# A change to a kernel

A Trainium2 kernel in raw Bass. Each change is traced through the code before it is run; then its result is given, and at the end why.

## The inputs

From the reference program:

~~~python
D_MODEL = 1024
BATCH = 1
SEQ = 256
DEPTH = 1
NSA_HEADS = 8
NSA_KV_HEADS = 2
NSA_GROUP = NSA_HEADS // NSA_KV_HEADS
NSA_HEAD_DIM = 128
CMP_BLOCK = 32
CMP_STRIDE = 16
CMP_HIDDEN = 256
SEL_BLOCK = 64
SEL_TOPK = 16
WINDOW = 512
NSA_Q_BLOCK = 64
MLA_HEADS = 8
MLA_Q_RANK = 384
MLA_KV_RANK = 256
MLA_NOPE_DIM = 128
MLA_ROPE_DIM = 64
MLA_QK_DIM = MLA_NOPE_DIM + MLA_ROPE_DIM
MLA_V_DIM = 128
MLA_Q_BLOCK = 128
D_FF = 2816
CONV_WIDTH = 3
ROPE_THETA = 10000.0
NORM_EPS = 1e-6
NEG_INF = -1e30
SEL_FORCE = 1e9
W_NSA_Q = NSA_HEADS * NSA_HEAD_DIM
W_NSA_KV = NSA_KV_HEADS * NSA_HEAD_DIM
IN_SPLITS = (W_NSA_Q,
             W_NSA_KV, W_NSA_KV,
             W_NSA_KV, W_NSA_KV,
             W_NSA_KV, W_NSA_KV,
             3 * NSA_HEADS,
             MLA_Q_RANK, MLA_KV_RANK,
             MLA_ROPE_DIM,
             2 * D_MODEL)
IN_WIDTH = sum(IN_SPLITS)
IN_OFFSETS = tuple(int(v) for v in np.cumsum(IN_SPLITS)[:-1])
DEPTH_2 = 2
N_ODD = DEPTH_2 // 2
def setup_inputs(seed=0):
    out = dict(first_inputs(seed))
    for name, value in second_inputs(seed + 1).items():
        if name != "x":
            out[name + "_2"] = value
    return out
def setup_inputs(seed=0):
    import zlib
    import numpy as np
    out = dict(_drawn_inputs(seed))
    spreads = {}
    factors = {'attn_norm': 7.677,
     'nsa_q_norm': 8.0,
     'nsa_kc_norm': 8.0,
     'nsa_ks_norm': 8.0,
     'nsa_kw_norm': 8.0,
     'cmp_k_pe': 3.802,
     'mla_cq_norm': 8.0,
     'mla_ckv_norm': 8.0,
     'mla_q_norm': 8.0,
     'mla_k_norm': 8.0,
     'b_conv': 39.477,
     'b_pw1_2': 52.765,
     'ln_b_2': 121.58,
     'b_pw2_2': 71.248,
     'ffn_norm': 8.0,
     'cmp_v_pe': 2.955,
     'norm_mix_pre_2': 11.499,
     'norm_mix_post_2': 27.969,
     'norm_ffn_pre_2': 13.598,
     'norm_ffn_post_2': 27.461,
     'b_dw_2': 34.159,
     'ln_g_2': 40.904,
     'b_forget_2': 8.0}
    for name, (base, spread) in spreads.items():
        noise = np.random.default_rng([zlib.crc32(name.encode()), seed]).standard_normal(out[name].shape)
        drawn = base * np.exp(spread * noise) if base else spread * noise
        out[name] = __import__('jax').numpy.asarray(drawn.astype(out[name].dtype))
    for name, factor in factors.items():
        out[name] = (out[name] * factor).astype(out[name].dtype)
    return out
~~~

## The kernel

This version passes the check below. Parts that the changes do not touch are left out, as marked.

~~~python
import numpy as np
import concourse.bass as bass
from concourse import mybir
F32 = mybir.dt.float32
F32R = mybir.dt.float32r
ACT = mybir.ActivationFunctionType
ALU = mybir.AluOpType
AX = mybir.AxisListType.X
D, S = 1024, 256
NF = 22
NEG = -1e30
EPS = 1e-6
# ... lines 13 to 46 left out
CMP = ((("ck", 0),), (("ck", 1),), (("ck", 2),), (("ck", 3),), (("cv", 0), ("cv", 1)), (("cv", 2), ("cv", 3)))
# ... lines 48 to 91 left out
class Count:
# ... lines 93 to 96 left out
    bn_stats = bn_aggr = wait_ge = then_inc = _op
# ... lines 98 to 100 left out
    def take(self, reader):
        self.i = (self.i + 1) % len(self.bufs)
        old, self.free[self.i] = self.free[self.i], reader
        return self.bufs[self.i], old
# ... lines 105 to 110 left out
def build(nc, ins, out):
# ... lines 112 to 196 left out
    Cv = sb("Cv", [128, 2, 1024])
# ... lines 198 to 200 left out
    bst, lnp = sb("bst", [128, 2, 4, 6]), sb("lnp", [128, 2, 4])
# ... lines 202 to 204 left out
    banks = [nc.alloc_psum_tensor(f"ps{i}", [128, 512], F32) for i in range(8)]
    SB, TB, OB = banks[3:5], banks[5:7], banks[7]
# ... lines 207 to 240 left out
    dft_p, dft_y, dft_done, cv_set, bn_set = (sig(n) for n in ("dft_p", "dft_y", "dft_done", "cv_set", "bn_set"))
    ln_var, ln_rstd, ln_x0, ln_x1, ln_hi, ln_turn, ln_silu = (
        sig(n) for n in ("ln_var", "ln_rstd", "ln_x0", "ln_x1", "ln_hi", "ln_turn", "ln_silu"))
# ... lines 244 to 271 left out
        for half, (a, b) in enumerate(parts(key)[2]):
# ... lines 273 to 279 left out
        for half, (a, b) in enumerate(parts(key)[2]):
# ... lines 281 to 292 left out
    G, M = Ring(banks[0:3]), Ring(banks[3:7])
    where = Places(banks[0])
    bank7 = [()]
# ... lines 296 to 344 left out
    def spin_pe(pe, name, n):
        b, old = G.take(spun(name))
        if old:
            pe.wait_ge(*old)
        for _ in range(n):
            ins_ = pe.matmul(b[:, 0:256], cc("ident"), con[:, 0:256], start=True, stop=True)
        ins_.then_inc(spun.hit(name), 1)
# ... lines 352 to 357 left out
        buf, old = sq_ring.take(stat(st, p))
# ... lines 359 to 364 left out
    def stat_pe(pe, st, p, src, n, first, last, ready, reader=None):
        pe.wait_ge(*ready)
        if first and bank7[0]:
            pe.wait_ge(*bank7[0])
        for j in range(n):
            ins_ = pe.matmul(banks[7][:, 0:256], ones[:], src[:, j * 256:(j + 1) * 256], start=first and j == 0,
                             stop=last and j == n - 1)
        ins_.then_inc(stat.hit(st, p), 1)
        if last:
            bank7[0] = reader or rs_ln(st)
# ... lines 375 to 382 left out
        buf, old = tm_ring.take(reader)
        if old:
            dve.wait_ge(*old)
        where[key] = buf
# ... lines 387 to 391 left out
    def norm_hi(act, gen, k, to, add=None, used=()):
# ... lines 393 to 400 left out
    def norm_lo(dve, gen, k, to, add=None):
# ... lines 402 to 410 left out
    def ada_mm_pe(pe, u):
        b, old = G.take(ada_row(u))
# ... lines 413 to 425 left out
    def ada_turn_pe(pe, u):
        b, old = G.take(mod_set(u))
# ... lines 428 to 455 left out
    def ada_sums_pe(pe, u):
        b, old = G.take(mod_set(u))
# ... lines 458 to 481 left out
    def head_pe(pe):
# ... lines 483 to 491 left out
        b, old = G.take(z_copy("kc"))
# ... lines 493 to 503 left out
    def head_act(act):
# ... lines 505 to 507 left out
        for j in range(4):
            ada_row_act(act, j)
            if j == 0:
# ... lines 511 to 514 left out
                rstd(act, "x0", stat("x0", 3), D, banks[7][:, 0:256], rst[0])
# ... lines 516 to 561 left out
        buf, old = zt_ring.take(rope_set(name))
# ... lines 563 to 574 left out
        pm, old = M.take(rope_b(name))
# ... lines 576 to 588 left out
        buf, old = rst_ring.take(rope_set(name))
# ... lines 590 to 615 left out
    def cmp_pe(pe, nm, ui):
        kv = ("ck", "cv").index(nm)
        if ui == 0:
            pe.wait_ge(*bank7[0])
# ... lines 620 to 623 left out
        for j in range(8):
            jj = ui * 8 + j
            g = 32 * (jj % 4)
            ins_ = pe.matmul(banks[7][g:g + 32, 0:256], xb[kv][:, jj, :], raw_of(key)[:, j * 256:j * 256 + 256],
                             start=jj < 4, stop=jj >= 28, tile_position=(0, g))
        ins_.then_inc(unit.hit(*key), 1)
        if ui == 3:
            bank7[0] = cmp_row(kv)
    def cmp_row_act(act, kv):
        act.wait_ge(*unit(("ck1", "cv1")[kv], 3))
        act.activation(hrow[kv][:], banks[7][:, 0:256], ACT.Copy).then_inc(cmp_row.hit(kv), 1)
    def hidden_pe(pe, kv):
        b, old = M.take(cmp_hid(kv, 2))
# ... lines 637 to 655 left out
    def key_pe(pe):
        b, old = G.take(cmp_set("k"))
# ... lines 658 to 665 left out
        buf, old = sq_ring.take(ones_done("kcmp"))
# ... lines 667 to 672 left out
        sm, old = M.take(rs_ln("kcmp"))
# ... lines 674 to 679 left out
        buf, old = rst_ring.take(cmp_set("k"))
# ... lines 681 to 686 left out
    def value_pe(pe):
        b, old = G.take(cmp_set("v"))
# ... lines 689 to 702 left out
    def gemm_pe(pe, key, act, ready, reader, by_k=False, hook=None):
        b, old = G.take(reader)
        if old:
            pe.wait_ge(*old)
        where[key] = b
# ... lines 708 to 786 left out
    def latent_pe(pe):
        for i in range(3):
            gemm_pe(pe, ("win", 10 + i), H, held, ev_act("ck", i))
        for n, key, k0, m in (("vs", ("win", 8), 0, 3), ("vw", ("win", 9), 3, 2)):
            b, old = G.take(ev_act(n))
# ... lines 792 to 798 left out
        b, old = G.take(gt_exp())
# ... lines 800 to 803 left out
        pm, old = M.take(rope_b("kr"))
# ... lines 805 to 808 left out
        for i in range(3):
            for half in range(2):
                b, old = G.take(ev_act("uq", i, half))
# ... lines 812 to 825 left out
        for half in range(4):
            b, old = G.take(ev_act("ukv", 0, half))
# ... lines 828 to 840 left out
        for half in range(4):
            b, old = G.take(ev_act("ukv", 1, half))
# ... lines 843 to 850 left out
        sm, old = M.take(rs_ln(n, p))
# ... lines 852 to 861 left out
        buf, old = sq_ring.take(m_stat(n, p))
# ... lines 863 to 867 left out
        buf, old = rst_ring.take(m_rope(n, p))
# ... lines 869 to 876 left out
    def latent_act(act):
# ... lines 878 to 881 left out
        for n, key, dst, lat, k0, m in (("vs", ("win", 8), vs, cqn, 0, 3), ("vw", ("win", 9), vw, ckvn, 3, 2)):
# ... lines 883 to 889 left out
            rstd(act, n, stat(n, m - 1), 128 * m, banks[7][:, 0:256], buf, free=old)
# ... lines 891 to 904 left out
        for half in range(4):
# ... lines 906 to 918 left out
        for half in range(4):
# ... lines 920 to 960 left out
        for half in range(4):
# ... lines 962 to 966 left out
        for half in range(4):
# ... lines 968 to 1190 left out
    def attn_pe(pe):
# ... lines 1192 to 1208 left out
        jobs_pe(pe, NSA, soft, filled(gate_pe, pe, ada), no_prep, [cmp_w(0), free[1]], [free[2], free[3]], bank7)
# ... lines 1210 to 1257 left out
                    dve.tensor_scalar(bc[:], bc[:], 0.5, None, ALU.mult).then_inc(mod_set.hit("half"), 1)
# ... lines 1259 to 1332 left out
        buf, old = sq_ring.take(ss(st, t, cb))
# ... lines 1334 to 1434 left out
    def turnx_pe(pe, gen, src, ready, reader, spins):
        for t, k in [(0, k) for k in range(8)] + [(1, k) for k in range(4)]:
            if k == 0 and spins[t]:
                spin_pe(pe, (gen, t), spins[t])
# ... lines 1439 to 1446 left out
        spin_pe(pe, (gen, "spread"), spins[2])
# ... lines 1448 to 1473 left out
        b, old = M.take(rn_set(gen))
# ... lines 1475 to 1611 left out
    def fox_pe(pe, i, hook=None):
# ... lines 1613 to 1615 left out
        else:
            b, old = G.take(fox_reader(i))
# ... lines 1618 to 1681 left out
    def mask_pe(pe, h):
        if not 0 <= h < 8:
            return
        b, old = G.take(f_mask(h))
# ... lines 1686 to 1691 left out
    def mix0_pe(pe, hook):
        for i in range(6, 12):
# ... lines 1694 to 1696 left out
            if i == 8:
                b, old = G.take(f_lf("rn"))
# ... lines 1699 to 1702 left out
        b, old = M.take(f_lf(3))
# ... lines 1704 to 1710 left out
        b, old = M.take(f_one("row"))
# ... lines 1712 to 1727 left out
        jobs_pe(pe, FOX, soft_f, fill, lambda h: mask_pe(pe, h), [free[0], free[1]], [free[2], free[3]], bank7)
# ... lines 1729 to 1800 left out
            if n in SHORT_AT:
                short_dve(dve, SHORT_AT.index(n))
        jobs_dve(dve, FOX, soft_f, fill, lambda h: mask_dve(dve, h), done)
    def mix0_pool(pool):
        pool.wait_ge(*unit("down", 11))
        pool.memset(fk[:], 0.0).then_inc(zeroed.hit("fk"), 1)
        pool.memset(fv[:], 0.0).then_inc(zeroed.hit("fv"), 1)
    FD = dft[:, 0:768].rearrange("p (t m) -> p t m", t=2)
    FW = dft[0:31, 768:1152]
    GI = dft[:, 1152:1920].rearrange("p (m t) -> p m t", m=3)
    def taps_pe(pe, m, half):
        b, old = M.take(dft_ws(m, half))
        if old:
            pe.wait_ge(*old)
        where["taps", m, half] = b
        pe.matmul(b[:], FW[:, m * 128:(m + 1) * 128], wdw[:, half * 512:(half + 1) * 512], start=True, stop=True).then_inc(
            dft_w.hit(m, half), 1)
    def taps_act(act, m, half):
        b, cols = where["taps", m, half], slice(half * 512, half * 512 + 512)
        act.wait_ge(*dft_w(m, half))
        if m == 1:
            act.mul(Wn[:, cols], b[:], -1.0)
        act.activation((Wr, Wi, Wc)[m][:, cols], b[:], ACT.Copy).then_inc(dft_ws.hit(m, half), 1)
    def glu_turn_pe(pe, c):
        if c % 2 == 0:
            b, old = M.take(u_copy(c // 2))
            if old:
                pe.wait_ge(*old)
            where["ut", c // 2] = b
        b, x = where["ut", c // 2], where["tm", "glu", c]
        pe.wait_ge(*glu(c))
        for t in range(2):
            ins_ = pe.transpose(b[:, t * 256 + c % 2 * 128:t * 256 + c % 2 * 128 + 128], x[:, t * 128:(t + 1) * 128], cc("ident"))
        ins_.then_inc(u_turn.hit(c), 1)
    def turned_act(act, p):
        act.wait_ge(*u_turn(2 * p + 1))
        if p >= 2:
            act.wait_ge(*dft_u(p - 2))
        act.activation(ut[p % 2][:], v2(where["ut", p][:]), ACT.Copy).then_inc(u_copy.hit(p), 1)
    def forward_pe(pe, p):
        a, old = M.take(dft_p(p, "c"))
        if old:
            pe.wait_ge(*old)
        c, old = M.take(dft_p(p, "c"))
        if old:
            pe.wait_ge(*old)
        where["A", p], where["C", p] = a, c
        pe.wait_ge(*u_copy(p))
        for m in range(3):
            o = (a[:, 0:256], a[:, 256:512], c[:, 0:256])[m]
            for t in range(2):
                ins_ = pe.matmul(o, FD[:, t, m * 128:(m + 1) * 128], ut[p % 2][:, t, :], start=t == 0, stop=t == 1)
        ins_.then_inc(dft_u.hit(p), 1)
    def product_dve(dve, p):
        a, y, cols = v2(where["A", p][:]), Ya[p % 2], slice(p * 256, p * 256 + 256)
        dve.wait_ge(*dft_u(p))
        if p == 0:
            dve.wait_ge(*dft_ws(2, 1))
        if p >= 2:
            dve.wait_ge(*dft_done(p - 2))
        if p >= 1:
            dve.wait_ge(*dft_y(p - 1))
        dve.tensor_tensor(Yb[:, 0, :], a[:, 1, :], Wn[:, cols], ALU.mult)
        dve.tensor_tensor(Yb[:, 1, :], a[:, 0, :], Wi[:, cols], ALU.mult)
        dve.tensor_tensor(y[:], a, bc2(Wr[:, cols]), ALU.mult).then_inc(dft_p.hit(p, "a"), 1)
        if p == 0:
            dve.wait_ge(*bdw_in())
        dve.tensor_tensor(Yc[0:58, cols], where["C", p][0:58, 0:256], Wc[0:58, cols], ALU.mult).then_inc(dft_p.hit(p, "c"), 1)
        dve.wait_ge(*dft_p(p, "a"))
        dve.tensor_tensor(y[:], y[:], Yb[:], ALU.add).then_inc(dft_y.hit(p), 1)
    def inverse_pe(pe, p):
        b, old = M.take(cv_set(p))
        if old:
            pe.wait_ge(*old)
        where["cv", p] = b
        pe.wait_ge(*dft_y(p))
        ys = (Ya[p % 2][:, 0, :], Ya[p % 2][:, 1, :], Yc[:, p * 256:p * 256 + 256])
        for t in range(2):
            for m in range(3):
                ins_ = pe.matmul(b[:, t * 256:(t + 1) * 256], GI[:, m, t * 128:(t + 1) * 128], ys[m], start=m == 0, stop=m == 2)
# ... lines 1881 to 1894 stand in the diff
        pe.wait_ge(*ln_x0(p // 2))
        pe.wait_ge(*ln_x1(p // 2))
        for m in range(2):
            for t in range(2):
                ins_ = pe.transpose(b[:, m * 256 + t * 128:m * 256 + t * 128 + 128],
                                    Cv[:, t, p * 256 + m * 128:p * 256 + m * 128 + 128], cc("ident"))
        ins_.then_inc(ln_turn.hit(p), 1)
    def mix1_pe(pe, hook):
        pe.wait_ge(*dft_in(1))
        for c in range(8):
            gemm_pe(pe, ("pw1", c), H, normed("mix1") if c == 0 else held, u_rn("pw1", c, 0), by_k=c == 0, hook=hook if c == 0 else None)
            if c == 1:
                rn_pe(pe, "mix1")
            if c < 3:
                taps_pe(pe, c, 0)
                taps_pe(pe, c, 1)
            if c == 2:
                glu_turn_pe(pe, 0)
            if c > 1:
                glu_turn_pe(pe, c - 1)
            if c in (3, 5, 7):
                forward_pe(pe, (c - 3) // 2)
# ... lines 1917 to 1925 stand in the diff
            ln_turn_pe(pe, p)
    def sigmoid_act(act, c):
        buf, old = zt_ring.take(glu(c))
        act.wait_ge(*u_rn("pw1", c, 1))
        if old:
            act.wait_ge(*old)
        where["sig", c] = buf
        act.activation(buf[:, 0:256], where["zz", c][:, 256:512], ACT.Sigmoid, bias=pc("b_pw1", 2 * c + 1)).then_inc(
            ev_act.hit("sig", c), 1)
    def glu_dve(dve, c):
        x = temp(dve, ("tm", "glu", c), u_turn(c))
        zz, old = rst_ring.take(glu(c))
        where["zz", c] = zz
        if c == 0:
            dve.wait_ge(*rn_set("mix1"))
        if old:
            dve.wait_ge(*old)
        dve.wait_ge(*unit("pw1", c))
        for m in (1, 0):
            mc = slice(m * 256, m * 256 + 256)
            dve.tensor_tensor(zz[:, mc], where["pw1", c][:, mc], rn[:], ALU.mult).then_inc(u_rn.hit("pw1", c, m), 1)
        dve.wait_ge(*u_rn("pw1", c, 0))
        dve.wait_ge(*ev_act("sig", c))
        dve.scalar_tensor_tensor(out=x[:, 0:256], in0=zz[:, 0:256], scalar=pc("b_pw1", 2 * c),
                                 in1=where["sig", c][:, 0:256], op0=ALU.add, op1=ALU.mult).then_inc(glu.hit(c), 1)
    def mix1_act(act):
        spread_act(act, "mix1", lambda k: pc("mix_pre", 8 + k))
        for c in range(8):
            next_hi(act, ("pw1", c))
            if 0 < c < 4:
                taps_act(act, c - 1, 0)
                taps_act(act, c - 1, 1)
            if c in (3, 5, 7):
                turned_act(act, (c - 3) // 2)
            if c in (5, 7):
                conv_act(act, (c - 5) // 2)
            if c == 0:
                xroots_act(act, "g0", "mix1")
            else:
                if c == 1:
                    rn_act(act, "mix1", u_rn("f0", 21))
                    sigmoid_act(act, 0)
                sigmoid_act(act, c)
        turned_act(act, 3)
        act.activation(lnp[:, :, 3], epst[:, 0:2], ACT.Silu)
        conv_act(act, 2)
        conv_act(act, 3)
        act.wait_ge(*ln_var("t1"))
        for half in range(2):
            x = Cv[:, 1, half * 512:(half + 1) * 512]
            act.activation(x, x, ACT.Identity, bias=lnp[:, 1, 1:2], scale=lnp[:, 1, 0:1]).then_inc(ln_x1.hit(half), 1)
        for k in range(8):
            x = where["tm", "ln", k][:, 0:256]
            act.wait_ge(*ln_turn(k // 2))
            if k >= 4:
                act.wait_ge(*n_lo("ln", k - 4))
            act.activation(x, where["lnT", k // 2][:, k % 2 * 256:k % 2 * 256 + 256], ACT.Silu, bias=pc("ln_b", k),
                           scale=pc("ln_g", k)).then_inc(ln_silu.hit(k), 1)
            if k == 0:
                act.wait_ge(*unit("pw1", 7))
            if k % 2:
                act.wait_ge(*ln_silu(k))
                act.activation(H[0][:, k, :], x, ACT.Copy).then_inc(n_hi.hit("ln", k), 1)
    def mix1_dve(dve):
        spread_dve(dve, "mix1", lambda k: pc("mix_pre", 8 + k))
        for c in range(8):
            next_lo(dve, ("pw1", c))
            if c in (4, 6):
                product_dve(dve, (c - 4) // 2)
            if c in (5, 7):
                stats_dve(dve, (c - 5) // 2)
            if c == 1:
                glu_dve(dve, 0)
# ... lines 1999 to 2006 stand in the diff
            ins_ = dve.bn_aggr(lnp[:, t, 1:3], bst[:, t, :, :])
        ins_.then_inc(ln_var.hit("aggr"), 1)
        dve.wait_ge(*ln_var("aggr"))
        dve.tensor_scalar(lnp[:, :, 2], lnp[:, :, 2], 1e-5, None, ALU.add).then_inc(ln_var.hit("eps"), 1)
        dve.wait_ge(*ln_rstd())
        dve.scalar_tensor_tensor(out=lnp[:, :, 1], in0=lnp[:, :, 1], scalar=-1.0, in1=lnp[:, :, 0], op0=ALU.mult,
                                 op1=ALU.mult).then_inc(ln_var.hit("t1"), 1)
        dve.wait_ge(*ln_var("t1"))
        for half in range(2):
            x = Cv[:, 0, half * 512:(half + 1) * 512]
            dve.tensor_scalar(x, x, lnp[:, 0, 0:1], lnp[:, 0, 1:2], ALU.mult, ALU.add).then_inc(ln_x0.hit(half), 1)
        for k in range(8):
            x = temp(dve, ("tm", "ln", k), n_lo("ln", k))
            dve.wait_ge(*ln_silu(k))
            if k % 2:
                norm_lo(dve, "ln", k, H)
            else:
                dve.tensor_copy(H[0][:, k, :], x[:, 0:256]).then_inc(ln_hi.hit(k), 1)
                dve.wait_ge(*ln_hi(k))
                dve.tensor_tensor(H[1][:, k, :], x[:, 0:256], H[0][:, k, :].bitcast(F32), ALU.subtract).then_inc(
                    n_lo.hit("ln", k), 1)
    def mix1_pool(pool):
        pool.wait_ge(*unit("g0", 11))
        pool.memset(Yc[:], 0.0).then_inc(zeroed.hit("Yc"), 1)
        pool.wait_ge(*ln_var("eps"))
        pool.tensor_tensor(lnp[:, :, 0], lnp[:, :, 2], epst[:, 2:4], ALU.pow).then_inc(ln_rstd.hit(), 1)
    def pe_program(pe):
        head_pe(pe)
        proj_pe(pe)
        latent_pe(pe)
        attn_pe(pe)
        wide_pe(pe, "wo", H, normed("O"))
        turnx_pe(pe, "F", Mt, scaled("F"), n_mul, (7, 1, 2))
        up_pe(pe, turn_late(pe, "F", Mt, scaled("F")))
        down_pe(pe)
        turnx_pe(pe, "mix0", X, added("down"), n_lo, (0, 2, 2))
        mix0_pe(pe, turn_late(pe, "mix0", X, added("down")))
        wide_pe(pe, "wout2", yc, normed("Y"))
        turnx_pe(pe, "ffn0", X, added("wout2"), n_lo, (0, 2, 2))
        ffn_pe(pe, "f0", "ffn0", turn_late(pe, "ffn0", X, added("wout2")))
        wide_pe(pe, "g0", gl, ffn_ready("f0"))
        turnx_pe(pe, "mix1", X, added("g0"), n_lo, (0, 2, 2))
        mix1_pe(pe, turn_late(pe, "mix1", X, added("g0")))
        wide_pe(pe, "pw2", H, normed("ln"), bias=True)
        turnx_pe(pe, "ffn1", X, added("pw2"), n_lo, (0, 2, 2))
        ffn_pe(pe, "f1", "ffn1", turn_late(pe, "ffn1", X, added("pw2")))
        wide_pe(pe, "g1", gl, ffn_ready("f1"))
    def act_program(act):
        head_act(act)
        proj_act(act)
        latent_act(act)
        attn_act(act)
        out_act(act, "wo", False, "F", True)
        up_act(act)
        out_act(act, "down", False, "mix0", False)
        mix0_act(act)
        out_act(act, "wout2", True, "ffn0", False)
        spread_act(act, "ffn0", lambda k: pc("ffn_pre", k))
        ffn_act(act, "f0", "ffn0", "wout2", rn_free=ev_dve("gb", 1))
        out_act(act, "g0", True, "mix1", False)
        mix1_act(act)
        out_act(act, "pw2", True, "ffn1", False)
        spread_act(act, "ffn1", lambda k: pc("ffn_pre", 8 + k))
        ffn_act(act, "f1", "ffn1", "pw2", rn_free=u_rn("pw1", 7, 0))
        out_act(act, "g1", True, None, False)
    def dve_program(dve):
        head_dve(dve)
        proj_dve(dve)
        latent_dve(dve)
        attn_dve(dve)
        out_dve(dve, "wo", False, "F", True, lambda cb: mod_set("half"))
        up_dve(dve)
        down_dve(dve)
        mix0_dve(dve)
        out_dve(dve, "wout2", True, "ffn0", False, lambda cb: bc_in(2))
        spread_dve(dve, "ffn0", lambda k: pc("ffn_pre", k))
        ffn_dve(dve, "f0", "ffn0")
        out_dve(dve, "g0", True, "mix1", False, lambda cb: bc_in(3))
        mix1_dve(dve)
        out_dve(dve, "pw2", True, "ffn1", False, lambda cb: bc_in(4))
        spread_dve(dve, "ffn1", lambda k: pc("ffn_pre", 8 + k))
        ffn_dve(dve, "f1", "ffn1")
        out_dve(dve, "g1", True, None, False, lambda cb: bc_in(5))
    def pool_program(pool):
        proj_pool(pool)
        latent_pool(pool)
        attn_pool(pool)
        mix0_pool(pool)
        mix1_pool(pool)
    def freed(key):
        if key[0] == "ada" and key[1] >= 4:
            return ada_sum(key[1], 7)
        return unit(*key) if key[0] in RAW else w_lo(key, 1)
# ... lines 2100 to 2143 left out
    rings = (G, M, sq_ring, zt_ring, rst_ring, tm_ring)
    for counting in (True, False):
        bank7[0] = ()
# ... lines 2147 to 2178 left out
        half = dim // 2
# ... lines 2180 to 2224 left out
def _layout(inp):
# ... lines 2226 to 2275 left out
    for n, s in (("ck", "cmp_k"), ("cv", "cmp_v")):
# ... lines 2277 to 2310 left out
~~~

## The check

Each version is built for the chip and then run in the instruction-level simulator with its race detector on. The run must end, and the outputs must be finite and agree with the reference within bounds. A version can fail by a data race, a semaphore race, a deadlock, NaN or inf, wrong values, a read of memory that it has not written, or a refusal by the build. The simulator fills memory that was never written with NaN and refuses most reads of bytes that still belong to an earlier tile.

## Change 1, to the kernel above

~~~diff
--- before.py
+++ after.py
@@ -1881,14 +1881,20 @@
         ins_.then_inc(dft_done.hit(p), 1)
     def conv_act(act, p):
         act.wait_ge(*dft_done(p))
+        if p == 3:
+            act.wait_ge(*bn_set(3))
         act.activation(Cv[:, :, p * 256:(p + 1) * 256], v2(where["cv", p][:]), ACT.Copy).then_inc(cv_set.hit(p), 1)
     def stats_dve(dve, p):
-        dve.wait_ge(*cv_set(p))
+        dve.wait_ge(*(dft_done(3) if p == 3 else cv_set(p)))
         for t in range(2):
-            ins_ = dve.bn_stats(bst[:, t, p, :], Cv[:, t, p * 256:(p + 1) * 256])
+            x = where["cv", 3][:, t * 256:t * 256 + 256] if p == 3 else Cv[:, t, p * 256:(p + 1) * 256]
+            ins_ = dve.bn_stats(bst[:, t, p, :], x)
         ins_.then_inc(bn_set.hit(p), 1)
     def ln_turn_pe(pe, p):
-        b, old = G.take(ln_silu(2 * p + 1))
+        if p == 3:
+            b, old, bank7[0] = banks[7], bank7[0], ln_silu(7)
+        else:
+            b, old = G.take(ln_silu(2 * p + 1))
         if old:
             pe.wait_ge(*old)
         where["lnT", p] = b
@@ -1917,9 +1923,8 @@
             if c in (4, 6):
                 inverse_pe(pe, (c - 4) // 2)
         glu_turn_pe(pe, 7)
+        forward_pe(pe, 3)
         inverse_pe(pe, 2)
-        forward_pe(pe, 3)
-        spin_pe(pe, "product", 4)
         inverse_pe(pe, 3)
         bias_pe(pe, "pw2", pb2, bpw_in())
         for p in range(4):
@@ -1999,8 +2004,8 @@
             if c:
                 glu_dve(dve, c)
         product_dve(dve, 2)
+        product_dve(dve, 3)
         stats_dve(dve, 2)
-        product_dve(dve, 3)
         stats_dve(dve, 3)
         dve.wait_ge(*bn_set(3))
         for t in range(2):
~~~

### Trace

**Step 1. The hunks, in order.**
- `conv_act`, for p = 3 only, gains `act.wait_ge(*bn_set(3))` before copying a PSUM bank into `Cv[:, :, 768:1024]`.
- `stats_dve`, for p = 3, waits on `dft_done(3)` instead of `cv_set(3)`. It reads the PSUM bank `where["cv", 3]` instead of `Cv`.
- `ln_turn_pe`, for p = 3, takes `banks[7]` instead of a G slot and sets `bank7[0]` to `ln_silu(7)`.
- `mix1_pe` puts `forward_pe(pe, 3)` before `inverse_pe(pe, 2)`. `spin_pe(pe, "product", 4)` goes, and one G take with it.
- `mix1_dve` puts `product_dve(dve, 3)` before `stats_dve(dve, 2)`.

**Step 2. M ring slots after the reorder.** The printed takes near the end are as follows. At c = 6, `inverse_pe(1)` takes a slot with reader `cv_set(1)`. At c = 7, `glu_turn_pe(6)` takes one with `u_copy(3)`, and `forward_pe(2)` takes two with `dft_p(2, "c")`. Then come two takes for `forward_pe(3)`, one for `inverse_pe(2)` and one for `inverse_pe(3)`.

M has four banks, so the last four takes wait on `cv_set(1)`, `u_copy(3)`, `dft_p(2, "c")` and `dft_p(2, "c")`. A3, C3, cv2 and cv3 therefore sit in four different banks. The reader of the cv3 slot stays `cv_set(3)`, and `conv_act(3)` now follows `bn_set(3)`. A later taker of that bank thus waits for both readers.

**Step 3. Does the new order deadlock?**
- PE: `forward_pe(3)` needs `u_copy(3)`, given by `turned_act(act, 3)`. That needs `u_turn(7)` (issued just before on PE) and `dft_u(1)`.
- PE: `inverse_pe(2)` needs `dft_y(2)` from `product_dve(2)`, which depends on `dft_u(2)`, `dft_done(0)` and `dft_y(1)`.
- DVE: `product_dve(3)` needs `dft_u(3)`, `dft_done(1)` and `dft_y(2)`. Nothing in it waits on DVE's later `stats_dve(2)`.
- `stats_dve(2)` waits on `cv_set(2)`, which needs `dft_done(2)`. ACT issues `conv_act(2)` before `conv_act(3)`, so the new wait on `bn_set(3)` cannot block it.
- `stats_dve(3)` needs `dft_done(3)` from `inverse_pe(3)`, which needs `dft_y(3)`, already produced. Then `conv_act(3)` runs.

The chain has no cycle.

**Step 4. Buffers of the moved product.** Does `product_dve(3)` overwrite `Ya[1]` or `Yb` too early? `Ya[1]` was last read by `inverse_pe(1)`, covered by `dve.wait_ge(*dft_done(p - 2))`. `Yb` was last read in the add of product 2, covered by `dve.wait_ge(*dft_y(p - 1))`. `ut[1]` is refilled only after `dft_u(1)`. Product 3's `Yc` columns 768:1024 are its own. These orders hold.

**Step 5. The new PSUM read.** `bn_stats` on `where["cv", 3][:, t * 256:t * 256 + 256]` reads 256 fp32 columns on 128 partitions, t = 0 then t = 1. The Trainium skill's page "PSUM — Partial Sum Buffer" lets VectorE read PSUM at element alignment, and there is one tensor input. The bank was written by `inverse_pe(3)`, whose last matmul carries `dft_done`. The same page says matmuls complete in program order, so both halves are there.

Could ACT's read of that bank collide with DVE's, as that page warns even for two reads? `conv_act(3)` waits on `bn_set(3)`, attached to the second `bn_stats`. The page calls the VectorE queue strict FIFO, so the first one precedes it. No collision in that bank.

**Step 6. Bank 7 for the last turn.** In `b, old, bank7[0] = banks[7], bank7[0], ln_silu(7)` the right side is evaluated first, so `old` is the former reader and PE waits for it if it is not empty. The four transposes fill columns 0:512, and ACT reads them through `where["lnT", 3]` for k = 6 and 7, ending in `ln_silu(7)`, the new stored reader. Whether `bias_pe` or `wide_pe` uses bank 7 is in lines left out. The printed uses give no conflict. G now gives its three banks to p = 0, 1, 2, behind `u_rn("pw1", 5..7, 0)`; the removed spin's only printed wait was its own slot's.

**Step 7. The wait that left `stats_dve`.** Before the change, `dve.wait_ge(*cv_set(3))` ordered DVE after ACT's write of `Cv[:, :, 768:1024]`. It did so for `bn_stats` and for everything later on DVE. Who else on DVE touches those bytes? This does:

`x = Cv[:, 0, half * 512:(half + 1) * 512]`, then `dve.tensor_scalar(x, x, ...)`.

For half = 0 the columns are 0:512, written by p = 0 and 1, and `stats_dve(1)` waited on `cv_set(1)`. For half = 1 the columns are 512:1024, written by `conv_act(2)` and `conv_act(3)`. `cv_set(2)` was waited on in `stats_dve(2)`; `cv_set(3)` must now come from somewhere else.

The waits on DVE after `stats_dve(3)` are:
- `bn_set(3)`, incremented by DVE itself;
- `ln_var("aggr")`, by DVE;
- `ln_rstd()`, by Pool, which waited only on `zeroed`-side work and `ln_var("eps")`, again DVE;
- `ln_var("t1")`, by DVE.

None of them descends from `cv_set(3)`. On ACT, `conv_act(3)` starts only once `bn_set(3)` arrives, so it runs beside `bn_aggr`, the epsilon add and the Pool power. The ACT write of `Cv[:, 0, 768:1024]` and DVE's in-place read and write of the same bytes have no order. The suspicion becomes a finding.

**Step 8. ACT's own half.** ACT waits on `ln_var("t1")`, then runs an Identity in place on `Cv[:, 1, 512:1024]` for half = 1. Formerly `ln_var("t1")` descended from `cv_set(3)` by way of DVE. Now it descends only from `dft_done(3)` and `bn_set(3)`, so ACT reads what its own earlier ACTIVATE wrote with no wait on completion.

Issue order alone does not prove the bytes have landed. The Trainium skill's VectorE page reports a stale same-engine read after write and names a semaphore among the things that remove it. Its measured cases include a ScalarE accumulator output used as the next op's `scale`. This is a second unordered pair.

PE's `ln_turn_pe` waits on `ln_x0(1)` and `ln_x1(1)`, which come after the racing accesses and repair neither.

**Step 9. Weighing.** The reorder, the M slots, the PSUM reads and the bank 7 turn hold on the printed lines. The moved statistic dropped the only edge from `cv_set(3)` to the normalisation of columns 768:1024. In simulated time the copy would likely finish before the later DVE chain, so values may well be right. The missing edge exists on every schedule, however, and a race detector that looks for ordering should report it. The forecast is a data race on `Cv` between `conv_act(3)` and the `ln_x0`/`ln_x1` updates of half 1.

Verdict before the run: it fails with a data race (chance of passing: 6 in 100).

### Result

The version failed with a data race.

~~~text
RaceCondition: Single-core race (core 0)
READ(Cv_174) without proper synchronization with prior op WRITE(Cv_174) which is Activation instruction #758, but this READ is only synchronized with Activation instructions through #757.
Prior Instruction I-10092 : ACT Activation wait:S[bn_set]>=4 out=[dt.float32@Cv_174_set+768:[[2048, 128], [1024, 2], [1, 256]]] in=[dt.float32@ps3_set:[[512, 128], [1, 512]], 0, 1, 0] func=ActivationFunctionType.Copy  update:S[cv_set]++1
Current Instruction I-12973 : DVE TensorScalarPtr out=[dt.float32@Cv_174_set+512:[[2048, 128], [1, 512]]] in=[dt.float32@Cv_174_set+512:[[2048, 128], [1, 512]], dt.float32@lnp_181_set:[[8, 128], [1, 1]], dt.float32@lnp_181_set+1:[[8, 128], [1, 1]]] op0=AluOpType.mult reverse0=False op1=AluOpType.add reverse1=False apply_transpose=False is_tensor_scalar_addr=False is_scalar_tensor_tensor=False is_tensor_tensor_scan=False negate_second_output=False  update:S[ln_x0]++1
~~~

## Trying a fix

Step 7 found it: the prior write is `conv_act(3)`, offset +768, ACT #758. The current `ln_x0` read covers 512 columns from +512 and knows ACT only through #757. Both half 1 updates, including step 8's ACT pair, need `cv_set(3)`.

~~~diff
--- before.py
+++ after.py
@@ -1978,4 +1978,6 @@
         act.wait_ge(*ln_var("t1"))
         for half in range(2):
+            if half == 1:
+                act.wait_ge(*cv_set(3))
             x = Cv[:, 1, half * 512:(half + 1) * 512]
             act.activation(x, x, ACT.Identity, bias=lnp[:, 1, 1:2], scale=lnp[:, 1, 0:1]).then_inc(ln_x1.hit(half), 1)
@@ -2019,4 +2021,6 @@
         dve.wait_ge(*ln_var("t1"))
         for half in range(2):
+            if half == 1:
+                dve.wait_ge(*cv_set(3))
             x = Cv[:, 0, half * 512:(half + 1) * 512]
             dve.tensor_scalar(x, x, lnp[:, 0, 0:1], lnp[:, 0, 1:2], ALU.mult, ALU.add).then_inc(ln_x0.hit(half), 1)
~~~

Both half 1 updates now follow completion of `conv_act(3)`; half 0 stays ordered through `stats_dve(1)`. The copy needs only `dft_done(3)` and `bn_set(3)`, both produced before these waits, so no cycle arises. `ln_turn_pe` inherits the order. What remains is a fault that the race hid, most likely in bank 7, whose use by `bias_pe` or `wide_pe` is left out. That risk is moderate. Chance of passing: 85 in 100.

The patched version passed the check.

The pass confirms that the two waits close the reported race and that no second fault shows in the simulator; the patched version was not run on a chip. The patch cures the fault and keeps the whole change. It gives up only the overlap of the last copy with the half 1 updates; half 0 may still run beside it. The ACT wait was not tested alone, so its need is not proven. The forecast's bank 7 doubt guessed at left-out lines.

## Why change 1 failed

The rule comes from the message: a read must be synchronised with the prior write. The overview skill page agrees that engines are independent and unsynced access is a real hazard. Before the change, `dve.wait_ge(*cv_set(p))` in `stats_dve` gave that order for p = 3, and ACT got it through `ln_var("t1")`.

On a chip nothing orders the two, so stale columns, or normalised ones overwritten, are possible. Neither outcome was observed: the version was not run on a chip.

The trace in hindsight. Step 7 decided it: it listed each DVE wait after `stats_dve(3)` and found that none comes from `cv_set(3)`.

One loose detail in step 7: "`zeroed`-side work" names no wait of Pool's. The printed wait is `pool.wait_ge(*unit("g0", 11))`; `zeroed` is what Pool increments. The conclusion stands, since that unit precedes the convolution.

Step 6 rested on left-out lines: `bias_pe` and `wide_pe` are not printed, so bank 7 was not fully closed. The patched version leaves that code unchanged and passes, which settles the doubt for the check.

Step 8's second pair, ACT's Identity on half 1, is not in the message. The patched version orders it with `act.wait_ge(*cv_set(3))`; no run shows whether the check would have reported it.

To carry over. When a reader is moved from a copy to the copy's source, list every later access to the copied bytes, on the copying engine too, and check that each is still ordered after the copy's completion, by a wait that descends from the copy's own increment or from one that can only come after it, or, on the copying engine itself, by such a wait or an explicit drain.
